# A change to a kernel

A Trainium2 kernel in Tile for eight cores. Each change is traced through the code before it is run; then its result is given, and at the end why.

## The inputs

From the reference program:

~~~python
D_MODEL = 1024
BATCH = 1
SEQ = 512
DEPTH = 1
DEC_BATCH = 1
DEC_SEQ = 512
PAST_LEN = 128
MEM_LEN = 256
MLA_HEADS = 8
QK_NOPE_DIM = 64
QK_ROPE_DIM = 32
V_HEAD_DIM = 64
Q_LORA_RANK = 384
KV_LORA_RANK = 256
MLA_WIDTH = MLA_HEADS * V_HEAD_DIM
FNET_GROUPS = 4
FNET_GROUP_DIM = 128
FNET_WIDTH = FNET_GROUPS * FNET_GROUP_DIM
MIX_WIDTH = MLA_WIDTH + FNET_WIDTH
IN_WIDTH = Q_LORA_RANK + KV_LORA_RANK + QK_ROPE_DIM + FNET_WIDTH
XATTN_HEADS = 4
XATTN_HEAD_DIM = D_MODEL // XATTN_HEADS
D_FF = -(-8 * D_MODEL // (3 * 256)) * 256
ROPE_BASE = 10000.0
Q_BLOCK = 128
NORM_EPS = 1e-6
kernel_name = "hymba_mla_fnet_memory_encoder"
_drawn_inputs = setup_float32
def setup_float32(seed: int = 0) -> dict:
    key = jax.random.key(0)
    ks = jax.random.split(key, 24)
    f32 = jnp.float32
    def w(k, shape, fan_in):
        return jax.random.normal(k, shape, f32) * (fan_in ** -0.5)
    def gain(k, shape):
        return 1.0 + 0.01 * jax.random.normal(k, shape, f32)
    L = DEPTH
    return {
        "x_prompt": jax.random.normal(ks[0], (BATCH, SEQ, D_MODEL), f32),
        "x_sample": jax.random.normal(ks[1], (DEC_BATCH, DEC_SEQ, D_MODEL), f32),
        "mem_prompt": jax.random.normal(ks[2], (BATCH, MEM_LEN, D_MODEL), f32),
        "mem_sample": jax.random.normal(ks[3], (DEC_BATCH, MEM_LEN, D_MODEL), f32),
        "ln_mix_g": gain(ks[4], (L, D_MODEL)),
        "w_in": w(ks[5], (L, D_MODEL, IN_WIDTH), D_MODEL),
        "q_norm_g": gain(ks[6], (L, Q_LORA_RANK)),
        "w_uq": w(ks[7], (L, Q_LORA_RANK, MLA_HEADS * (QK_NOPE_DIM + QK_ROPE_DIM)), Q_LORA_RANK),
        "kv_norm_g": gain(ks[8], (L, KV_LORA_RANK)),
        "w_ukv": w(ks[9], (L, KV_LORA_RANK, MLA_HEADS * (QK_NOPE_DIM + V_HEAD_DIM)), KV_LORA_RANK),
        "w_fnet": w(ks[10], (L, FNET_GROUPS, FNET_GROUP_DIM, FNET_GROUP_DIM), FNET_GROUP_DIM),
        "w_out": w(ks[11], (L, MIX_WIDTH, D_MODEL), MIX_WIDTH),
        "ln_x_g": gain(ks[12], (L, D_MODEL)),
        "mem_norm_g": gain(ks[13], (L, D_MODEL)),
        "w_xq": w(ks[14], (L, D_MODEL, D_MODEL), D_MODEL),
        "w_xkv": w(ks[15], (L, D_MODEL, 2 * D_MODEL), D_MODEL),
        "w_xo": w(ks[16], (L, D_MODEL, D_MODEL), D_MODEL),
        "ln_ffn_g": gain(ks[17], (L, D_MODEL)),
        "w_gate_up": w(ks[18], (L, D_MODEL, 2 * D_FF), D_MODEL),
        "w_down": w(ks[19], (L, D_FF, D_MODEL), D_FF),
        "final_norm_g": gain(ks[20], (D_MODEL,)),
    }
def setup_float32(seed=0):
    import zlib
    import numpy as np
    out = dict(_drawn_inputs(seed))
    spreads = {}
    factors = {'ln_mix_g': 8.0,
     'q_norm_g': 8.0,
     'kv_norm_g': 8.0,
     'ln_x_g': 8.0,
     'mem_norm_g': 8.0,
     'ln_ffn_g': 8.0,
     'final_norm_g': 5.908}
    for name, (base, spread) in spreads.items():
        noise = np.random.default_rng([zlib.crc32(name.encode()), seed]).standard_normal(out[name].shape)
        drawn = base * np.exp(spread * noise) if base else spread * noise
        out[name] = __import__('jax').numpy.asarray(drawn.astype(out[name].dtype))
    for name, factor in factors.items():
        out[name] = (out[name] * factor).astype(out[name].dtype)
    return out
def setup_inputs():
    return {k: jnp.asarray(v).astype(jnp.bfloat16) for k, v in setup_float32(0).items()}
~~~

## The kernel

This version passes the check below. Parts that the changes do not touch are left out, as marked.

~~~python
import numpy as np
from concourse import mybir
import concourse.bass as bass
from concourse.libnrt import PhysicalAddress, get_dma_mask_from_physical, logical_to_physical_core_id
from concourse.kernels.custom_comms.operand import DstId, remote_transfer
BF = mybir.dt.bfloat16
F32 = mybir.dt.float32
F16 = mybir.dt.float16
FR = mybir.dt.float32r
ACTF = mybir.ActivationFunctionType
OP = mybir.AluOpType
AX = mybir.AxisListType
ALL = ("core_a", "core_b", "hbm")
G8 = [list(range(8))]
D, DFF = 1024, 2816
def input_shard_spec():
    return {
        "x_prompt": (None, ALL, None),
        "x_sample": (None, ALL, None),
        "mem_prompt": (None, ("core_b", "hbm"), None),
        "mem_sample": (None, ("core_b", "hbm"), None),
        "w_fnet": (None, ("core_b", "hbm"), None, None),
    }
# ... lines 24 to 29 left out
    sc = 96.0 ** -0.5
# ... lines 31 to 45 left out
def _gather_plan(arm):
    rank = arm.logical % 8
    first = arm.logical - rank
    phys = [logical_to_physical_core_id(first + r, arm.node_id_4 & 1, trn_type="TRN2") for r in range(8)]
    assert phys[rank] == arm.pa.phys, (phys, arm)
    masks = [get_dma_mask_from_physical(p, phys[0]) for p in phys]
    return rank, phys[0], masks[rank], sum(bin(m).count("1") for m in masks[1:])
def kernel(tc, ins, outs):
    nc = tc.nc
# ... lines 55 to 59 left out
    PB = "R p S b t -> S p b R t"
    PA, PG = "R p S f -> S p R f", "R p f -> S p R f"
    with tc.sbuf_pool(name="w", bufs=1) as wp, tc.sbuf_pool(name="act", bufs=1) as ap, \
            tc.sbuf_pool(name="rot", bufs=2) as rp, tc.sbuf_pool(name="slots", bufs=10) as sl, \
            tc.psum_pool(name="ps", bufs=1) as pp:
        def ps(shape, dt=F32):
            return pp.tile(shape, dt, name="mm", bufs=6)
        def pst(shape, dt=F16):
            return pp.tile(shape, dt, name="tp", bufs=2)
        def slot(shape, dt=BF):
            return sl.tile(shape, dt, name="slot")
        def a4(shape, dt):
            return ap.tile(shape, dt, name="a4", bufs=5)
        def a2(shape, dt=F16):
            return ap.tile(shape, dt, name="a2", bufs=10)
        ld = nc.sync.dma_start
        def after(inst, dep):
            tc.add_manual_dep(inst.ins, dep.ins.name, mybir.DependencyInfo(mybir.DependencyClass.Sync, mybir.DependencyReason.DATA), reason="weights behind the exchange")
        warmt = wp.tile([128, 512], BF, name="warmt")
        nc.vector.memset(warmt[:], 1.0)
        ones = warmt[:, 0:128]
        identb = wp.tile([128, 128], BF, name="identb")
        nc.gpsimd.affine_select(identb[:], ones, [[-1, 128]], OP.is_equal, 0.0, base=0, channel_multiplier=1)
        identb = identb[:]
        mhalf = wp.tile([128, 1], F32, name="mhalf")
        nc.gpsimd.memset(mhalf[:], -0.5)
        ones32 = wp.tile([128, 128], F32, name="ones32")
        nc.gpsimd.memset(ones32[:], 1.0)
        tiny = wp.tile([128, 1], F32, name="tiny")
        nc.vector.memset(tiny[:], 1.0)
        nc.scalar.activation(tiny[:], tiny[:], ACTF.Sqrt)
        pairs_ = wp.tile([128, 4, 32], F32, name="pairs")
        nc.gpsimd.memset(pairs_[:], 0.0)
        ident32 = wp.tile([128, 128], F32, name="ident32")
        nc.vector.tensor_copy(ident32[:], identb)
        for i in range(4):
            nc.gpsimd.tensor_copy(pairs_[32 * i:32 * i + 32], ident32[32 * i:32 * i + 32, 32 * i:32 * i + 32].unsqueeze(1).to_broadcast([32, 4, 32]))
        ident = wp.tile([128, 128], F16, name="ident")
        nc.vector.tensor_copy(ident[:], identb)
        ident = ident[:]
        kp = tc.keep_in_program_order
        def warm(n, src=None):
            p = ps([128, 512])
            for _ in range(n):
                kp(nc.tensor.matmul(p[:], lhsT=ones if src is None else src[:, 0:128], rhs=warmt[:], start=True, stop=True))
        def behind(inst, dep):
            tc.add_manual_dep(inst.ins, dep.ins.name, mybir.DependencyInfo(mybir.DependencyClass.NoSync, mybir.DependencyReason.DATA), reason="queue order")
            return inst
        xt = wp.tile([128, D], BF, name="xt")
        ld(out=xt[0:64, :], in_=ins["x_prompt"][0])
        ld(out=xt[64:128, :], in_=ins["x_sample"][0])
        graw1 = wp.tile([8, 128], BF, name="graw1")
        ld(out=graw1[:], in_=ins["ln_mix_g"][0].rearrange("(k p) -> k p", p=128))
# ... lines 113 to 118 left out
        mt = wp.tile([128, D], BF, name="mt")
        ld(out=mt[0:64, :], in_=ins["mem_prompt"][0])
        ld(out=mt[64:128, :], in_=ins["mem_sample"][0])
        rope = wp.tile([128, 3, 64], F32, name="rope")
        ld(out=rope[:], in_=rope_d[bass.ds(pid * 128, 128), :].rearrange("p (a t) -> p a t", a=3))
        ld(out=win_kv[:], in_=w_in[:, :, 384:672])
        graw = wp.tile([29, 128], BF, name="graw")
        goff = {"ln_mix_g": (0, 8)}
        o = 0
        for nme, k in (("mem_norm_g", 8), ("q_norm_g", 3), ("kv_norm_g", 2), ("ln_x_g", 8), ("ln_ffn_g", 8)):
            ld(out=graw[o:o + k, :], in_=ins[nme][0].rearrange("(k p) -> k p", p=128))
            goff[nme] = (8 + o, k)
# ... lines 131 to 137 left out
        small = wp.tile([128, 256], F16, name="small")
        ld(out=small[:], in_=small_d[:, :])
        cosc, sinc = (small[:, i * 128:(i + 1) * 128] for i in range(2))
        wfn = wp.tile([128, 128], BF, name="wfn")
        ld(out=wfn[:], in_=ins["w_fnet"][0, 0])
        w_xkv = ins["w_xkv"][0].rearrange("(k p) n -> p k n", p=128)
        wxk = wp.tile([128, 8, 128], BF, name="wxk")
        wxv = wp.tile([128, 8, 128], BF, name="wxv")
# ... lines 146 to 151 left out
        vT = wp.tile([128, 2, 8, 64], F16, name="vT")
        ur = wp.tile([128, 8, 64], F16, name="ur")
        orv = wp.tile([128, 8, 128], F16, name="orv")
        yr = wp.tile([128, 8, 64], F16, name="yr")
        gT = wp.tile([128, 37], F32, name="gT")
        def gain(nme):
            a, k = goff[nme]
            return gT[:, a:a + k]
        def gmul(out, src, g, n):
            return nc.vector.tensor_tensor(out, src, g.unsqueeze(2).to_broadcast([128, g.shape[1], n]), OP.mult)
        def rstd(parts, n, width):
            ms = rp.tile([128, 1], F32, name="ms")
            if parts.shape[1] > 1:
                nc.vector.tensor_reduce(ms[0:n, :], parts, AX.X, OP.add)
                nc.vector.tensor_scalar(ms[0:n, :], ms[0:n, :], 1.0 / width, 1e-6, OP.mult, OP.add)
            else:
                nc.vector.tensor_scalar(ms[0:n, :], parts, 1.0 / width, 1e-6, OP.mult, OP.add)
            r = rp.tile([128, 1], F32, name="rstd")
            nc.gpsimd.tensor_tensor(r[0:n, :], ms[0:n, :], mhalf[0:n, :], OP.pow)
            return r
        junk = rp.tile([128, D], BF, name="junk", bufs=1)
        with tc.collective(replica_groups=G8, shared_outs=[mTr[:], kfull[:], vT[64:128], qr[:], ur[:]], sems=5) as cc:
# ... lines 174 to 182 left out
            hT = a4([128, 2, 8, 128], F16)
            def split(tmp, dst):
                hi = nc.scalar.copy(dst[:, 0], tmp)
                return hi, nc.vector.tensor_tensor(dst[:, 1], tmp, dst[:, 0], OP.subtract)
            gm = gain("ln_mix_g")
            for j in range(2):
                tmp = rp.tile([128, 4, 128], F32, name="htmp")
                gmul(tmp[:], xtp[:, 4 * j:4 * j + 4, :], gm[:, 4 * j:4 * j + 4], 128)
                hi_, lo_ = split(tmp[:], hT[:, :, 4 * j:4 * j + 4, :])
            xss = rp.tile([128, 1], F32, name="xss")
            nc.scalar.activation(junk[:], xt[:], ACTF.Square, accum_out=xss[:])
            vx = rp.tile([128, 1], F32, name="vx")
            nc.vector.tensor_scalar(vx[:], xss[:], 1.0 / D, 1e-6, OP.mult, OP.add)
            sx = rp.tile([128, 1], F32, name="sx")
            nc.scalar.activation(sx[:], vx[:], ACTF.Sqrt)
            rx = rp.tile([128, 1], F32, name="rx")
            nc.vector.reciprocal(rx[:], sx[:])
            diag = rp.tile([128, 2, 128], F32, name="diag", bufs=1)
            nc.vector.tensor_scalar(diag[:, 0, :], ident32[:], rx[:, 0:1], None, OP.mult)
            nc.vector.tensor_scalar(diag[:, 1, :], ident32[:], vx[:, 0:1], 1e-6, OP.mult, OP.mult)
            last = [None]
            def project(wt, c0, nb, passes, p=None, ms=None):
                p = ps([128, nb, 128]) if p is None else p
                for m in ms or range(nb):
                    for a_ in range(passes):
                        for k in range(8):
                            last[0] = nc.tensor.matmul(p[:, m, :], lhsT=wt[:, k, c0 + m * 128:c0 + (m + 1) * 128], rhs=hT[:, a_, k, :], start=(k == 0 and a_ == 0), stop=(k == 7 and a_ == passes - 1))
                return p
# ... lines 211 to 217 left out
            bc = wp.tile([128, 2, 128], F32, name="bc")
# ... lines 219 to 221 left out
            wq8 = wp.tile([128, 3, 8, 128], BF, name="wq8")
            wkr = wp.tile([128, 8, 128], BF, name="wkr")
            for dst, src_, w in ((0, 256, 32), (32, 256, 32), (64, 272, 16), (80, 256, 16), (96, 272, 16), (112, 256, 16)):
                nc.gpsimd.tensor_copy(wkr[:, :, dst:dst + w], win_kv[:, :, src_:src_ + w])
            mss = rp.tile([128, 1], F32, name="mss")
            behind(nc.scalar.activation(junk[:], mt[:], ACTF.Square, accum_out=mss[:]), hi_)
            rm = rstd(mss[:, :], 128, D)
            mdiag = rp.tile([128, 64], F16, name="mdiag", bufs=1)
# ... lines 230 to 235 left out
            def sqr(p, nb):
                sq = rp.tile([128, 3, 128], BF, name="sq")
                nc.scalar.activation(sq[:, 0:nb, :], p[:], ACTF.Square)
                return sq
            def stats(sq, nb, nm):
                s = ps([128, 128])
                for m in range(nb):
                    nc.tensor.matmul(s[:], lhsT=ones, rhs=sq[:, m, :], start=(m == 0), stop=(m == nb - 1))
                ms = rp.tile([128, 128], F32, name="lms")
                nc.vector.scalar_tensor_tensor(ms[:], s[:], 1.0 / (nb * 128), evB, OP.mult, OP.add)
                sr = rp.tile([128, 128], F32, name="lsr")
                nc.scalar.activation(sr[:], ms[:], ACTF.Sqrt)
                rr = wp.tile([128, 128], F32, name="lr_" + nm)
                nc.vector.reciprocal(rr[:], sr[:])
                return rr
            v2 = lambda t: t.rearrange("p (b t) -> p b t", b=2)
            sqq = sqr(pq, 3)
            cq = wp.tile([128, 2, 3, 128], F16, name="cq")
            ctmp = rp.tile([128, 3, 128], F32, name="ctmp")
# ... lines 255 to 269 left out
            ckv = wp.tile([128, 2, 2, 128], F16, name="ckv")
            ctmp = rp.tile([128, 3, 128], F32, name="ctmp")
# ... lines 272 to 276 left out
            qs = wp.tile([128, 128], F32, name="qs")
# ... lines 278 to 293 left out
            kr1 = rp.tile([128, 128], F32, name="kr1", bufs=1)
            kr2 = rp.tile([128, 128], F32, name="kr2", bufs=1)
# ... lines 296 to 299 left out
            kfin = wp.tile([128, 128], FR, name="kfin")
# ... lines 301 to 313 left out
            iv = cc.remote_dma_broadcast_einops(vT[64:128], vsend[64:128].rearrange("p s (b t) -> p s b t", b=2), remote_sem=sv, rearrange=PB)
            cc.wait_inc(sm_, im, acquire=[mTr[:]])
            cc.wait_inc(sq_, iq, acquire=[qr[:]])
            cc.wait_inc(sk, ik, acquire=[kfull[:]])
            cc.wait_inc(sv, iv, acquire=[vT[64:128]])
            cc.wait_inc(su, iu, acquire=[ur[:]])
        def wload(nme, gate=None):
            t = [slot([128, 4, 1024]) for _ in range(2)]
            s = ins[nme][0].rearrange("(k p) n -> p k n", p=128)
            for k in range(8):
                i = ld(out=t[k // 4][:, k % 4, :], in_=s[:, k, :])
                if gate is not None:
                    after(i, gate)
            return lambda k, sl_: t[k // 4][:, k % 4, sl_]
        after(ld(out=dft[:, 2:4], in_=dft_s[:, 2:4]), gate)
        wout = wload("w_out", gate)
        wgu = wp.tile([128, 8, 704], BF, name="wgu")
        wg = ins["w_gate_up"][0].rearrange("(k p) n -> p k n", p=128)
        kr_, vr_ = slot([128, 8, 512], F16), slot([128, 8, 512], F16)
        with tc.collective(replica_groups=G8, shared_outs=[kr_[:], vr_[:], orv[0:64], yr[:]], sems=4) as cc:
# ... lines 334 to 339 left out
            gmat = wp.tile([128, 256], F16, name="gmat")
# ... lines 341 to 346 left out
            def four1(j):
                p = ps([128, 2, 256])
                for i in range(2):
                    t = 2 * j + i
                    nc.tensor.matmul(p[:, i, :], lhsT=ur[:, 2 * t:2 * t + 2, :].rearrange("p r t -> p (r t)"), rhs=gmat[:], start=True, stop=True)
                nc.vector.tensor_copy(pu[:, 2 * j:2 * j + 2, :], p[:])
# ... lines 353 to 374 left out
            def at_s(n):
                b, i = its[n]
                sp = ps([128, 512])
                kp(nc.tensor.matmul(sp[:], lhsT=qr[:, b, 2 * i:2 * i + 2, :].rearrange("p r t -> p (r t)"), rhs=kfull[:, :, b * 64:b * 64 + 64], start=True, stop=True))
                nm = rp.tile([128, 1], F32, name="nm", bufs=4)
                kp(nc.vector.tensor_reduce(nm[:], sp[:], AX.X, OP.max, negate=True))
                pt = rp.tile([128, 512], F16, name="pt", bufs=3)
                sm = rp.tile([128, 1], F32, name="sm", bufs=4)
                kp(nc.scalar.activation(pt[:], sp[:], ACTF.Exp, bias=nm[:], accum_out=sm[:]))
                st[n] = (pt, sm)
            def at_n(n):
                pt, sm = st[n]
                ri = rp.tile([128, 1], F32, name="ri", bufs=4)
                kp(nc.vector.reciprocal(ri[:], sm[:]))
                pn = rp.tile([128, 512], F16, name="pn", bufs=3)
                kp(nc.vector.tensor_scalar(pn[:], pt[:], ri[:, 0:1], None, OP.mult))
                st[n] = pn
            def at_t(n):
                pn = st[n]
                tp = pst([128, 4, 128])
                for c in range(4):
                    kp(nc.tensor.transpose(tp[:, c, :], pn[:, c * 128:(c + 1) * 128], ident))
                pT = rp.tile([128, 4, 128], F16, name="pT", bufs=3)
                kp((nc.vector.tensor_copy if n % 2 else nc.scalar.copy)(pT[:], tp[:]))
                st[n] = pT
            def at_o(n):
                b, i = its[n]
                pT = st[n]
                op_ = ps([64, 128])
                for c in range(4):
                    kp(nc.tensor.matmul(op_[:], lhsT=vtok[:, b, c, :], rhs=pT[:, c, :], start=(c == 0), stop=(c == 3)))
                st["o"] = kp(nc.scalar.copy(osend[:, 2 * i:2 * i + 2, b, :], op_[:].rearrange("p (s t) -> p s t", s=2)))
            def four2():
                p = ps([128, 512])
                for t in range(4):
                    for a in range(2):
                        kp(nc.tensor.matmul(p[:], lhsT=pu[:, t, a * 128:(a + 1) * 128], rhs=dft[:, t, a * 512:(a + 1) * 512], start=(a == 0 and t == 0), stop=(a == 1 and t == 3)))
                kp(nc.scalar.copy(ysend[:].rearrange("p s t -> p (s t)"), p[:]))
                return cc.remote_dma_broadcast_einops(yr[:], ysend[:], remote_sem=sy, rearrange=PA)
            for n in range(-3, 8):
                if n + 3 < 8:
# ... lines 416 to 422 left out
                if 0 <= n:
                    at_o(n)
            io = cc.remote_dma_broadcast_einops(orv[0:64], osend[:].rearrange("p s b t -> p s (b t)"), remote_sem=so, rearrange=PA)
            i0 = cc.remote_dma_broadcast_einops(kr_[:], kvm[:, 0:512], remote_sem=r0, repeat=PG)
            i1 = cc.remote_dma_broadcast_einops(vr_[:], kvm[:, 512:1024], remote_sem=r1, repeat=PG)
            kvt = cc.triggers[-1]
            cc.wait_inc(r0, i0, acquire=[kr_[:]])
            cc.wait_inc(r1, i1, acquire=[vr_[:]])
            cc.wait_inc(sy, iy, acquire=[yr[:]])
            cc.wait_inc(so, io, acquire=[orv[0:64]])
        wxo = wload("w_xo", kvt)
        for c0, cn, src_ in ((0, 320, 32), (320, 32, 0), (352, 352, DFF)):
            for j in range(2):
                i_ = ld(out=wgu[:, 4 * j:4 * j + 4, c0:c0 + cn], in_=wg[:, 4 * j:4 * j + 4, bass.ds(pid * 352 + src_, cn)])
                after(i_, kvt)
        gfin = wp.tile([128, 256], BF, name="gfin")
        for n in range(4):
            i_ = ld(out=gfin[32 * n:32 * n + 32], in_=ins["final_norm_g"][n * 256:(n + 1) * 256].unsqueeze(0).to_broadcast([32, 256]))
            after(i_, kvt)
        xg = [slot([128, 2, 8, 4, 64], F16) for _ in range(2)]
        wdr = ins["w_down"][0].rearrange("(r x) n -> x r n", x=352)
        wdt = []
        def load_wd(m, gate, rs_=(0, 2, 4, 6)):
            pair = wd_t[m]
            for r in rs_:
                for p0, pn, f0 in (((0, 128, 32 + m * 128),) if m < 2 else ((0, 64, 288), (64, 32, 0))):
                    after(ld(out=pair[r // 4][p0:p0 + pn, r % 4:r % 4 + 2, :], in_=wdr[f0:f0 + pn, r:r + 2, :]), gate)
            if rs_[-1] == 6:
                wdt.append(pair)
        ya = [slot([128, 8, 2, 256]) for _ in range(2)]
        for t in ya:
            nc.gpsimd.memset(t[:], 0.0)
        wd_t = [[slot([128, 4, 1024]) for _ in range(2)] for _ in range(3)]
        yrv = a2([128, 4, 128])
        nc.gpsimd.tensor_copy(yrv[:].rearrange("p g (b t) -> p g b t", b=2), yr[:].rearrange("p (b g) t -> p g b t", b=2))
        ov = orv[0:64].rearrange("p (j two) t -> p j two t", two=2)
        oe = a2([128, 4, 128])
        nc.vector.tensor_copy(oe[0:64], ov[:, :, 0, :])
        nc.vector.tensor_copy(oe[64:128], ov[:, :, 1, :])
        load_wd(0, kvt, (0,))
        x2 = a4([128, D], F32)
        x2h = a2([128, D])
        ss2 = rp.tile([128, 2], F32, name="ss2")
        order = [4, 5, 6, 7, 0, 1, 2, 3]
        halves = [ps([128, 512]) for _ in range(2)]
        for part in range(2):
            for n in range(2):
                p = halves[n]
                cols = slice(n * 512, (n + 1) * 512)
                if part == 0:
                    nc.tensor.matmul(p[:], lhsT=identb, rhs=xt[:, cols], start=True, stop=False)
                for k in order[4 * part:4 * part + 4]:
                    nc.tensor.matmul(p[:], lhsT=(oe[:, k, :] if k < 4 else yrv[:, k - 4]), rhs=wout(k, cols), start=False, stop=(k == 3))
                if part == 1:
                    nc.scalar.copy(x2h[:, cols], p[:])
                    nc.vector.tensor_copy(x2[:, cols], p[:])
        xT = a2([128, 8, 128])
        gx = gain("ln_x_g")
        for j in range(2):
            tp = pst([128, 4, 128])
            for k in range(4):
                nc.tensor.transpose(tp[:, k, :], x2h[:, (4 * j + k) * 128:(4 * j + k + 1) * 128], ident)
            gmul(xT[:, 4 * j:4 * j + 4, :], tp[:], gx[:, 4 * j:4 * j + 4], 128)
        nc.scalar.activation(junk[:], x2h[:], ACTF.Square, accum_out=ss2[:, 0:1])
        r2 = rstd(ss2[:, 0:1], 128, D)
        sc2 = rp.tile([128, 1], F32, name="sc2")
        nc.vector.tensor_scalar(sc2[:], r2[:], 1.0 / 16, None, OP.mult)
        qx = a2([128, 8, 128])
        pxT = a2([128, 8, 128])
        oxT = a2([128, 8, 128])
        sts = {}
        def xq(h):
            p = ps([128, 2, 128])
            for m in range(2):
                for k in range(8):
                    nc.tensor.matmul(p[:, m, :], lhsT=wxqt[h // 2][:, k, (2 * (h % 2) + m) * 128:(2 * (h % 2) + m + 1) * 128], rhs=xT[:, k, :], start=(k == 0), stop=(k == 7))
            nc.scalar.copy(qx[:, 2 * h:2 * h + 2, :], p[:])
        def xs(h):
            sp = ps([128, 256])
            for b in range(2):
                for c in range(2):
                    nc.tensor.matmul(sp[b * 64:b * 64 + 64, :], lhsT=qx[:, 2 * h + c, b * 64:b * 64 + 64], rhs=kr_[:, 2 * h + c, b * 256:b * 256 + 256], start=(c == 0), stop=(c == 1))
            nm = rp.tile([128, 1], F32, name="nm", bufs=4)
            nc.vector.tensor_reduce(nm[:], sp[:], AX.X, OP.max, negate=True)
            nb = rp.tile([128, 1], F32, name="nbx")
            nc.vector.tensor_scalar(nb[:], nm[:], sc2[:, 0:1], None, OP.mult)
            pt = rp.tile([128, 512], F16, name="pt", bufs=3)
            sm = rp.tile([128, 1], F32, name="sm", bufs=4)
            nc.scalar.activation(pt[:, 0:256], sp[:], ACTF.Exp, bias=nb[:], scale=sc2[:, 0:1], accum_out=sm[:])
            ri = rp.tile([128, 1], F32, name="ri", bufs=4)
            nc.vector.reciprocal(ri[:], sm[:])
            pn = rp.tile([128, 512], F16, name="pn", bufs=3)
            nc.vector.tensor_scalar(pn[:, 0:256], pt[:, 0:256], ri[:, 0:1], None, OP.mult)
            sts[h] = pn
        def xt_(h):
            tp = pst([128, 2, 128])
            for m in range(2):
                nc.tensor.transpose(tp[:, m, :], sts[h][:, m * 128:(m + 1) * 128], ident)
            nc.vector.tensor_copy(pxT[:, 2 * h:2 * h + 2, :], tp[:])
        def xo(h):
            p = ps([128, 2, 128])
            for m_ in range(2):
                dd = 2 * h + m_
                for b in range(2):
                    for m in range(2):
                        nc.tensor.matmul(p[:, m_, b * 64:b * 64 + 64], lhsT=vr_[:, dd, (b * 2 + m) * 128:(b * 2 + m + 1) * 128],
                                         rhs=pxT[:, h * 2 + m, b * 64:b * 64 + 64], start=(m == 0), stop=(m == 1))
            nc.scalar.copy(oxT[:, 2 * h:2 * h + 2, :], p[:])
        x3p = [None, None]
        def wo(n, ks):
            for k in ks:
                nc.tensor.matmul(x3p[n][:], lhsT=oxT[:, k, :], rhs=wxo(k, slice(n * 512, (n + 1) * 512)), start=(k == 0), stop=(k == 7))
        xq(0)
        xq(1)
        xs(0)
        xq(2)
        xs(1)
        xt_(0)
        xq(3)
        xs(2)
        xo(0)
        xt_(1)
        xs(3)
        x3p[:] = [ps([128, 512]) for _ in range(2)]
        wo(0, (0, 1))
        xo(1)
        xt_(2)
        wo(1, (0, 1))
        xo(2)
        xt_(3)
        wo(0, (2, 3))
        wo(1, (2, 3))
        xo(3)
        wo(0, (4, 5))
        wo(1, (4, 5))
        x3h = wp.tile([128, D], F16, name="x3h")
        ss3 = rp.tile([128, 2], F32, name="ss3")
        ss4 = rp.tile([128, 4], F32, name="ss4")
        arv = [[wp.tile([128, 8, 64], F16, name=f"arv{b}{m}") for m in range(3)] for b in range(2)]
        rsg = wp.tile([128, 8, 128], F32, name="rsg")
        MB = (128, 128, 96)
        with tc.collective(replica_groups=G8, shared_outs=[xg[0][:], xg[1][:], rsg[:], ya[0][:], ya[1][:], *[t[0:MB[m]] for a in arv for m, t in enumerate(a)]], sems=8) as cc:
            fT = a2([128, 2, 2, 4, 64])
            gf = gain("ln_ffn_g")
            xinc = {}
            for n in range(2):
                p = x3p[n]
                cols = slice(n * 512, (n + 1) * 512)
                wo(n, (6, 7))
                nc.vector.tensor_tensor(x3h[:, cols], p[:], x2[:, cols], OP.add)
                tp = pst([128, 4, 128])
                for k in range(4):
                    kp(nc.tensor.transpose(tp[:, k, :], x3h[:, (4 * n + k) * 128:(4 * n + k + 1) * 128], ident))
                for b in range(2):
                    gmul(fT[:, n, b], tp[:, :, b * 64:b * 64 + 64], gf[:, 4 * n:4 * n + 4], 64)
                    xinc[b, n] = cc.remote_dma_broadcast_einops(xg[b][:, n].rearrange("p r k t -> p r (k t)"), fT[:, n, b].rearrange("p k t -> p (k t)"), remote_sem=cc.sems[b if n == 0 else 2], repeat=PG)
                nc.scalar.activation(junk[:, cols], x3h[:, cols], ACTF.Square, accum_out=ss3[:, n:n + 1])
            warm(7)
            r3 = rstd(ss3[:], 128, D)
            d3 = rp.tile([128, 128], F32, name="d3", bufs=1)
            nc.vector.tensor_scalar(d3[:], ident32[:], r3[:, 0:1], None, OP.mult)
            rp_ = pst([128, 128], F32)
            kp(nc.tensor.matmul(rp_[:], lhsT=ones32[:], rhs=d3[:], start=True, stop=True))
            rs3 = wp.tile([128, 128], F32, name="rs3")
            rsc = nc.scalar.copy(rs3[:], rp_[:])
            ir = cc.remote_dma_broadcast_einops(rsg[:], rs3[:], remote_sem=cc.sems[2], repeat=PG)
            nc.scalar.activation(tiny[:], rs3[:, 0:1], ACTF.Silu, scale=0.0)
            load_wd(0, rsc, (2, 4, 6))
            for b in range(2):
                cc.wait_inc(cc.sems[b], xinc[b, 0], acquire=[xg[b][:, 0]])
            cc.wait_inc(cc.sems[2], xinc[0, 1] + xinc[1, 1] + ir, acquire=[xg[0][:, 1], xg[1][:, 1], rsg[:]])
            GC, UC = (0, 128, 256), (384, 512, 640)
            def gu_mm(b, m, kh, pair):
                ks = range(4 * kh, 4 * kh + 4)
                for k in ks:
                    kp(nc.tensor.matmul(pair[0][:], lhsT=wgu[:, k, GC[m]:GC[m] + 128], rhs=xg[b][:, kh, :, k % 4, :], start=(k == 0), stop=(k == 7)))
                for k in ks:
                    if m < 2:
                        kp(nc.tensor.matmul(pair[1][:], lhsT=wgu[:, k, UC[m]:UC[m] + 128], rhs=xg[b][:, kh, :, k % 4, :], start=(k == 0), stop=(k == 7)))
                    else:
                        for h in range(2):
                            kp(nc.tensor.matmul(pair[1][64 * h:64 * h + 64, 0:4, :], lhsT=wgu[:, k, 640:704], rhs=xg[b][:, kh, 4 * h:4 * h + 4, k % 4, :], start=(k == 0), stop=(k == 7)))
            ainc = [[], []]
            def gu_out(b, m, pair):
                M = MB[m]
                rs = rsg[0:M, :, b * 64:b * 64 + 64]
                gn = rp.tile([128, 8, 64], F16, name="gn", bufs=2)
                nc.vector.tensor_tensor(gn[0:M], pair[0][0:M], rs, OP.mult)
                sg = rp.tile([128, 8, 64], F16, name="sg", bufs=2)
                nc.scalar.activation(sg[0:M], gn[0:M], ACTF.Silu)
                un = rp.tile([128, 8, 64], F16, name="gn", bufs=2)
                if m < 2:
                    nc.vector.tensor_tensor(un[0:M], pair[1][0:M], rs, OP.mult)
                else:
                    nc.vector.tensor_tensor(un[64:96], pair[0][96:128], rsg[96:128, :, b * 64:b * 64 + 64], OP.mult)
                    for h in range(2):
                        q = slice(64 * h, 64 * h + 64)
                        nc.vector.tensor_tensor(un[0:64, 4 * h:4 * h + 4], pair[1][q, 0:4], rsg[q, 4 * h:4 * h + 4, b * 64:b * 64 + 64], OP.mult)
                asend = a2([128, 8, 64])
                am = nc.vector.tensor_tensor(asend[0:M], un[0:M], sg[0:M], OP.mult)
                if b == 0 and m != 1:
                    load_wd(1 if m == 0 else 2, am)
                sem = 3 if b == 0 else (4 if m < 2 else 5)
                ainc[b].append(cc.remote_dma_broadcast_einops(arv[b][m][0:M], asend[0:M], remote_sem=cc.sems[sem], rearrange=PA))
            def new_pair():
                return [ps([128, 8, 64]) for _ in range(2)]
            pairs = [new_pair() for _ in range(3)]
            for kh in range(2):
# ... lines 631 to 634 left out
            def gu1(m):
                pair = new_pair()
                for kh in range(2):
                    gu_mm(1, m, kh, pair)
                gu_out(1, m, pair)
            def resid(b):
                p = [ps([128, 256]) for _ in range(2)]
                for g in range(2):
                    for n in range(4):
                        q = b * 64 + g * 32
                        kp(nc.tensor.matmul(p[g][32 * n:32 * n + 32], lhsT=ident[:, q:q + 32], rhs=x3h[:, n * 256:(n + 1) * 256], start=True, stop=False))
                return p
            def down(b, p, g, m):
                M = MB[m]
                for r in range(8):
                    for n in range(4):
                        kp(nc.tensor.matmul(p[g][32 * n:32 * n + 32], lhsT=arv[b][m][0:M, r, g * 32:g * 32 + 32], rhs=wdt[m][r // 4][0:M, r % 4, n * 256:(n + 1) * 256],
                                            start=False, stop=(m == 2 and r == 7)))
            def squares(b, p, g):
                return nc.scalar.activation(junk[:, 0:256], p[g][:], ACTF.Square, scale=1.0 / 32, accum_out=ss4[:, 2 * b + g:2 * b + g + 1])
            def tail(b, p, g0, ng, sem):
                gs = slice(g0, g0 + ng)
                tot = pst([128, 2], F32)
                kp(nc.tensor.matmul(tot[:, 0:ng], lhsT=pairs_[:].rearrange("p a t -> p (a t)"), rhs=ss4[:, 2 * b + g0:2 * b + g0 + ng], start=True, stop=True))
                yg = a2([128, 2, 256], F32)
                for g in range(ng):
                    kp(nc.vector.tensor_tensor(yg[:, g], p[g0 + g][:], gfin[:], OP.mult))
                ms = rp.tile([128, 2], F32, name="ms2")
                kp(nc.vector.tensor_scalar(ms[:, 0:ng], tot[:, 0:ng], 1e-6, None, OP.add))
                r = rp.tile([128, 2], F32, name="rstd2")
                nc.gpsimd.tensor_tensor(r[:, 0:ng], ms[:, 0:ng], mhalf[:].to_broadcast([128, ng]), OP.pow)
                for g in range(ng):
                    dst = ya[b][:, 0, g0 + g]
                    if g == 0:
                        kp(nc.vector.tensor_scalar(dst, yg[:, g], r[:, g:g + 1], None, OP.mult))
                    else:
                        nc.scalar.activation(dst, yg[:, g], ACTF.Copy, scale=r[:, g:g + 1])
                for arm in tc.SwitchCoreId([mybir.EngineType.Pool], n=256):
                    rank, dst, mask, total = _gather_plan(arm)
                    pa = PhysicalAddress.from_phys(dst)
                    if rank == 0:
                        cc.wait_inc(sem, total, acquire=[ya[b][:, 1:, gs]])
                    else:
                        cc.remote_dma_fused([remote_transfer(
                            dst_ids=[DstId(rid=pa.rid, pnc=pa.pnc)], dma_engine_mask=mask, remote_sem=sem.sem,
                            src=ya[b][:, 0, gs], dst=ya[b][:, rank, gs])])
            gu1(0)
            cc.wait_inc(cc.sems[3], sum(ainc[0]), acquire=[t[0:MB[m]] for m, t in enumerate(arv[0])])
            gu1(1)
            dn0 = resid(0)
# ... lines 685 to 688 left out
            for g in range(2):
                down(0, dn0, g, 2)
                squares(0, dn0, g)
            cc.wait_inc(cc.sems[4], sum(ainc[1][0:2]), acquire=[arv[1][0][:], arv[1][1][:]])
            cc.wait_inc(cc.sems[5], ainc[1][2], acquire=[arv[1][2][0:96]])
            dn1 = resid(1)
            down(1, dn1, 0, 0)
# ... lines 696 to 712 left out
~~~

## The check

Each version is built for the chip and then run in the instruction-level simulator with its race detector on. The run must end, and the outputs must be finite and agree with the reference within bounds. A version can fail by a data race, a semaphore race, a deadlock, NaN or inf, wrong values, a read of memory that it has not written, or a refusal by the build. The simulator fills memory that was never written with NaN and refuses most reads of bytes that still belong to an earlier tile. Tile gives a tile its slot at its first write; tiles of one tag take their slots in the order in which the code first writes them, while other ready work may be reordered; a deadlock over slots is found when the kernel is built.

## Change 1, to the kernel above

~~~diff
--- before.py
+++ after.py
@@ -94,6 +94,9 @@
         nc.vector.tensor_copy(ident32[:], identb)
         for i in range(4):
             nc.gpsimd.tensor_copy(pairs_[32 * i:32 * i + 32], ident32[32 * i:32 * i + 32, 32 * i:32 * i + 32].unsqueeze(1).to_broadcast([32, 4, 32]))
+        pairs2 = wp.tile([128, 2, 64], F32, name="pairs2")
+        for i in range(2):
+            nc.gpsimd.tensor_copy(pairs2[64 * i:64 * i + 64], ident32[64 * i:64 * i + 64, 64 * i:64 * i + 64].unsqueeze(1).to_broadcast([64, 2, 64]))
         ident = wp.tile([128, 128], F16, name="ident")
         nc.vector.tensor_copy(ident[:], identb)
         ident = ident[:]
@@ -430,6 +433,7 @@
             cc.wait_inc(r1, i1, acquire=[vr_[:]])
             cc.wait_inc(sy, iy, acquire=[yr[:]])
             cc.wait_inc(so, io, acquire=[orv[0:64]])
+        kvt = st["o"]
         wxo = wload("w_xo", kvt)
         for c0, cn, src_ in ((0, 320, 32), (320, 32, 0), (352, 352, DFF)):
             for j in range(2):
@@ -453,144 +457,155 @@
         for t in ya:
             nc.gpsimd.memset(t[:], 0.0)
         wd_t = [[slot([128, 4, 1024]) for _ in range(2)] for _ in range(3)]
-        yrv = a2([128, 4, 128])
-        nc.gpsimd.tensor_copy(yrv[:].rearrange("p g (b t) -> p g b t", b=2), yr[:].rearrange("p (b g) t -> p g b t", b=2))
         ov = orv[0:64].rearrange("p (j two) t -> p j two t", two=2)
         oe = a2([128, 4, 128])
         nc.vector.tensor_copy(oe[0:64], ov[:, :, 0, :])
-        nc.vector.tensor_copy(oe[64:128], ov[:, :, 1, :])
+        nc.scalar.copy(oe[64:128], ov[:, :, 1, :])
         load_wd(0, kvt, (0,))
-        x2 = a4([128, D], F32)
-        x2h = a2([128, D])
+        x2h = a2([128, 2, 512])
+        xT = a2([128, 2, 2, 4, 64])
+        qx = a2([128, 2, 8, 64])
+        pxT = a2([128, 2, 2, 2, 128])
+        oxT = a2([128, 2, 8, 64])
+        x3b = wp.tile([128, 2, 512], F16, name="x3b")
         ss2 = rp.tile([128, 2], F32, name="ss2")
-        order = [4, 5, 6, 7, 0, 1, 2, 3]
-        halves = [ps([128, 512]) for _ in range(2)]
-        for part in range(2):
-            for n in range(2):
-                p = halves[n]
-                cols = slice(n * 512, (n + 1) * 512)
-                if part == 0:
-                    nc.tensor.matmul(p[:], lhsT=identb, rhs=xt[:, cols], start=True, stop=False)
-                for k in order[4 * part:4 * part + 4]:
-                    nc.tensor.matmul(p[:], lhsT=(oe[:, k, :] if k < 4 else yrv[:, k - 4]), rhs=wout(k, cols), start=False, stop=(k == 3))
-                if part == 1:
-                    nc.scalar.copy(x2h[:, cols], p[:])
-                    nc.vector.tensor_copy(x2[:, cols], p[:])
-        xT = a2([128, 8, 128])
+        ss3 = rp.tile([128, 2], F32, name="ss3")
+        ss4 = rp.tile([128, 4], F32, name="ss4")
         gx = gain("ln_x_g")
-        for j in range(2):
+        gf = gain("ln_ffn_g")
+        HS = (slice(0, 64), slice(64, 128))
+        px2, px3, r2s, sts = [None, None], [None, None], {}, {}
+        def w_out(b, ks):
+            if ks[0] == 4:
+                px2[b] = ps([128, 512])
+                for n in range(2):
+                    kp(nc.tensor.matmul(px2[b][HS[n]], lhsT=identb[:, HS[b]], rhs=xt[:, n * 512:(n + 1) * 512], start=True, stop=False))
+            for k in ks:
+                for n in range(2):
+                    kp(nc.tensor.matmul(px2[b][HS[n]], lhsT=(oe[:, k, HS[b]] if k < 4 else yr[:, 4 * b + k - 4, :]), rhs=wout(k, slice(n * 512, (n + 1) * 512)), start=False, stop=(k == 3)))
+            if ks[-1] == 3:
+                nc.scalar.copy(x2h[:, b], px2[b][:])
+                nc.scalar.activation(junk[:, 0:512], x2h[:, b], ACTF.Square, scale=1.0 / 32, accum_out=ss2[:, b:b + 1])
+        def to_features(b, src, dst, g):
             tp = pst([128, 4, 128])
             for k in range(4):
-                nc.tensor.transpose(tp[:, k, :], x2h[:, (4 * j + k) * 128:(4 * j + k + 1) * 128], ident)
-            gmul(xT[:, 4 * j:4 * j + 4, :], tp[:], gx[:, 4 * j:4 * j + 4], 128)
-        nc.scalar.activation(junk[:], x2h[:], ACTF.Square, accum_out=ss2[:, 0:1])
-        r2 = rstd(ss2[:, 0:1], 128, D)
-        sc2 = rp.tile([128, 1], F32, name="sc2")
-        nc.vector.tensor_scalar(sc2[:], r2[:], 1.0 / 16, None, OP.mult)
-        qx = a2([128, 8, 128])
-        pxT = a2([128, 8, 128])
-        oxT = a2([128, 8, 128])
-        sts = {}
-        def xq(h):
-            p = ps([128, 2, 128])
-            for m in range(2):
+                kp(nc.tensor.transpose(tp[:, k, :], src[:, b, k * 128:(k + 1) * 128], ident))
+            return [gmul(dst[:, b, n], tp[:, :, HS[n]], g[:, 4 * n:4 * n + 4], 64) for n in range(2)]
+        def row_rstd(ss, b, mul):
+            tot = pst([128, 1], F32)
+            kp(nc.tensor.matmul(tot[:], lhsT=pairs2[:].rearrange("p a t -> p (a t)"), rhs=ss[:, b:b + 1], start=True, stop=True))
+            ms = rp.tile([128, 1], F32, name="ms")
+            nc.vector.tensor_scalar(ms[:], tot[:], 1e-6, mul, OP.add, OP.mult)
+            r = rp.tile([128, 1], F32, name="rstd", bufs=4)
+            nc.gpsimd.tensor_tensor(r[:], ms[:], mhalf[:], OP.pow)
+            return r
+        def xq(b, hp):
+            p = ps([128, 4, 64])
+            for m in range(4):
                 for k in range(8):
-                    nc.tensor.matmul(p[:, m, :], lhsT=wxqt[h // 2][:, k, (2 * (h % 2) + m) * 128:(2 * (h % 2) + m + 1) * 128], rhs=xT[:, k, :], start=(k == 0), stop=(k == 7))
-            nc.scalar.copy(qx[:, 2 * h:2 * h + 2, :], p[:])
-        def xs(h):
+                    kp(nc.tensor.matmul(p[:, m, :], lhsT=wxqt[hp][:, k, m * 128:(m + 1) * 128], rhs=xT[:, b, k // 4, k % 4, :], start=(k == 0), stop=(k == 7)))
+            nc.scalar.copy(qx[:, b, 4 * hp:4 * hp + 4, :], p[:])
+        def xs(b, hp):
             sp = ps([128, 256])
-            for b in range(2):
-                for c in range(2):
-                    nc.tensor.matmul(sp[b * 64:b * 64 + 64, :], lhsT=qx[:, 2 * h + c, b * 64:b * 64 + 64], rhs=kr_[:, 2 * h + c, b * 256:b * 256 + 256], start=(c == 0), stop=(c == 1))
+            for c in range(2):
+                for hh in range(2):
+                    dd = 4 * hp + 2 * hh + c
+                    kp(nc.tensor.matmul(sp[HS[hh]], lhsT=qx[:, b, dd, :], rhs=kr_[:, dd, b * 256:b * 256 + 256], start=(c == 0), stop=(c == 1)))
+            sc = r2s[b][:, 0:1]
             nm = rp.tile([128, 1], F32, name="nm", bufs=4)
             nc.vector.tensor_reduce(nm[:], sp[:], AX.X, OP.max, negate=True)
             nb = rp.tile([128, 1], F32, name="nbx")
-            nc.vector.tensor_scalar(nb[:], nm[:], sc2[:, 0:1], None, OP.mult)
+            nc.vector.tensor_scalar(nb[:], nm[:], sc, None, OP.mult)
             pt = rp.tile([128, 512], F16, name="pt", bufs=3)
             sm = rp.tile([128, 1], F32, name="sm", bufs=4)
-            nc.scalar.activation(pt[:, 0:256], sp[:], ACTF.Exp, bias=nb[:], scale=sc2[:, 0:1], accum_out=sm[:])
+            nc.scalar.activation(pt[:, 0:256], sp[:], ACTF.Exp, bias=nb[:], scale=sc, accum_out=sm[:])
             ri = rp.tile([128, 1], F32, name="ri", bufs=4)
             nc.vector.reciprocal(ri[:], sm[:])
             pn = rp.tile([128, 512], F16, name="pn", bufs=3)
             nc.vector.tensor_scalar(pn[:, 0:256], pt[:, 0:256], ri[:, 0:1], None, OP.mult)
-            sts[h] = pn
-        def xt_(h):
+            sts[b, hp] = pn
+        def xt_(b, hp):
             tp = pst([128, 2, 128])
             for m in range(2):
-                nc.tensor.transpose(tp[:, m, :], sts[h][:, m * 128:(m + 1) * 128], ident)
-            nc.vector.tensor_copy(pxT[:, 2 * h:2 * h + 2, :], tp[:])
-        def xo(h):
-            p = ps([128, 2, 128])
-            for m_ in range(2):
-                dd = 2 * h + m_
-                for b in range(2):
+                kp(nc.tensor.transpose(tp[:, m, :], sts[b, hp][:, m * 128:(m + 1) * 128], ident))
+            nc.vector.tensor_copy(pxT[:, b, hp], tp[:])
+        def xo(b, hp):
+            p = ps([128, 4, 64])
+            for hh in range(2):
+                for m_ in range(2):
+                    dd = 4 * hp + 2 * hh + m_
                     for m in range(2):
-                        nc.tensor.matmul(p[:, m_, b * 64:b * 64 + 64], lhsT=vr_[:, dd, (b * 2 + m) * 128:(b * 2 + m + 1) * 128],
-                                         rhs=pxT[:, h * 2 + m, b * 64:b * 64 + 64], start=(m == 0), stop=(m == 1))
-            nc.scalar.copy(oxT[:, 2 * h:2 * h + 2, :], p[:])
-        x3p = [None, None]
-        def wo(n, ks):
+                        kp(nc.tensor.matmul(p[:, 2 * hh + m_, :], lhsT=vr_[:, dd, (b * 2 + m) * 128:(b * 2 + m + 1) * 128], rhs=pxT[:, b, hp, m, HS[hh]], start=(m == 0), stop=(m == 1)))
+            nc.scalar.copy(oxT[:, b, 4 * hp:4 * hp + 4, :], p[:])
+        def wo(b, ks):
+            if ks[0] == 0:
+                px3[b] = ps([128, 512])
             for k in ks:
-                nc.tensor.matmul(x3p[n][:], lhsT=oxT[:, k, :], rhs=wxo(k, slice(n * 512, (n + 1) * 512)), start=(k == 0), stop=(k == 7))
-        xq(0)
-        xq(1)
-        xs(0)
-        xq(2)
-        xs(1)
-        xt_(0)
-        xq(3)
-        xs(2)
-        xo(0)
-        xt_(1)
-        xs(3)
-        x3p[:] = [ps([128, 512]) for _ in range(2)]
-        wo(0, (0, 1))
-        xo(1)
-        xt_(2)
-        wo(1, (0, 1))
-        xo(2)
-        xt_(3)
-        wo(0, (2, 3))
-        wo(1, (2, 3))
-        xo(3)
-        wo(0, (4, 5))
-        wo(1, (4, 5))
-        x3h = wp.tile([128, D], F16, name="x3h")
-        ss3 = rp.tile([128, 2], F32, name="ss3")
-        ss4 = rp.tile([128, 4], F32, name="ss4")
+                for n in range(2):
+                    kp(nc.tensor.matmul(px3[b][HS[n]], lhsT=oxT[:, b, k, :], rhs=wxo(k, slice(n * 512, (n + 1) * 512)), start=(k == 0), stop=(k == 7)))
+            if ks[-1] == 7:
+                for c in range(2):
+                    cols = slice(c * 256, (c + 1) * 256)
+                    nc.vector.tensor_tensor(x3b[:, b, cols], px3[b][:, cols], x2h[:, b, cols], OP.add)
+                nc.scalar.activation(junk[:, 0:512], x3b[:, b], ACTF.Square, scale=1.0 / 32, accum_out=ss3[:, b:b + 1])
+        w_out(0, [4, 5, 6, 7])
+        w_out(0, [0, 1, 2, 3])
+        w_out(1, [4, 5, 6, 7])
+        to_features(0, x2h, xT, gx)
+        w_out(1, [0, 1, 2, 3])
+        r2s[0] = row_rstd(ss2, 0, 256.0)
+        xq(0, 0)
+        to_features(1, x2h, xT, gx)
+        xq(0, 1)
+        xs(0, 0)
+        r2s[1] = row_rstd(ss2, 1, 256.0)
+        xq(1, 0)
+        xs(0, 1)
+        xq(1, 1)
+        xt_(0, 0)
+        xs(1, 0)
+        xo(0, 0)
+        xt_(0, 1)
+        xs(1, 1)
+        wo(0, [0, 1, 2, 3])
+        xo(0, 1)
+        xt_(1, 0)
+        wo(0, [4, 5, 6, 7])
+        xo(1, 0)
+        xt_(1, 1)
+        wo(1, [0, 1])
         arv = [[wp.tile([128, 8, 64], F16, name=f"arv{b}{m}") for m in range(3)] for b in range(2)]
         rsg = wp.tile([128, 8, 128], F32, name="rsg")
         MB = (128, 128, 96)
         with tc.collective(replica_groups=G8, shared_outs=[xg[0][:], xg[1][:], rsg[:], ya[0][:], ya[1][:], *[t[0:MB[m]] for a in arv for m, t in enumerate(a)]], sems=8) as cc:
             fT = a2([128, 2, 2, 4, 64])
-            gf = gain("ln_ffn_g")
             xinc = {}
-            for n in range(2):
-                p = x3p[n]
-                cols = slice(n * 512, (n + 1) * 512)
-                wo(n, (6, 7))
-                nc.vector.tensor_tensor(x3h[:, cols], p[:], x2[:, cols], OP.add)
-                tp = pst([128, 4, 128])
-                for k in range(4):
-                    kp(nc.tensor.transpose(tp[:, k, :], x3h[:, (4 * n + k) * 128:(4 * n + k + 1) * 128], ident))
-                for b in range(2):
-                    gmul(fT[:, n, b], tp[:, :, b * 64:b * 64 + 64], gf[:, 4 * n:4 * n + 4], 64)
-                    xinc[b, n] = cc.remote_dma_broadcast_einops(xg[b][:, n].rearrange("p r k t -> p r (k t)"), fT[:, n, b].rearrange("p k t -> p (k t)"), remote_sem=cc.sems[b if n == 0 else 2], repeat=PG)
-                nc.scalar.activation(junk[:, cols], x3h[:, cols], ACTF.Square, accum_out=ss3[:, n:n + 1])
-            warm(7)
-            r3 = rstd(ss3[:], 128, D)
-            d3 = rp.tile([128, 128], F32, name="d3", bufs=1)
-            nc.vector.tensor_scalar(d3[:], ident32[:], r3[:, 0:1], None, OP.mult)
-            rp_ = pst([128, 128], F32)
-            kp(nc.tensor.matmul(rp_[:], lhsT=ones32[:], rhs=d3[:], start=True, stop=True))
+            def x3_send(b):
+                to_features(b, x3b, fT, gf)
+                for n in range(2):
+                    xinc[b, n] = cc.remote_dma_broadcast_einops(xg[b][:, n].rearrange("p r k t -> p r (k t)"), fT[:, b, n].rearrange("p k t -> p (k t)"), remote_sem=cc.sems[n if b == 0 else 2], repeat=PG)
+            x3_send(0)
+            wo(1, [2, 3])
+            xo(1, 1)
+            wo(1, [4, 5, 6, 7])
             rs3 = wp.tile([128, 128], F32, name="rs3")
-            rsc = nc.scalar.copy(rs3[:], rp_[:])
+            def rs_rows(b):
+                r3 = row_rstd(ss3, b, 1.0)
+                d3 = rp.tile([128, 64], F32, name="d3")
+                nc.vector.tensor_scalar(d3[0:64], ident32[0:64, 0:64], r3[0:64, 0:1], None, OP.mult)
+                rp_ = pst([128, 64], F32)
+                kp(nc.tensor.matmul(rp_[:], lhsT=ones32[0:64], rhs=d3[0:64], start=True, stop=True))
+                return nc.scalar.copy(rs3[:, HS[b]], rp_[:])
+            rs_rows(0)
+            x3_send(1)
+            warm(2)
+            rsc = rs_rows(1)
             ir = cc.remote_dma_broadcast_einops(rsg[:], rs3[:], remote_sem=cc.sems[2], repeat=PG)
             nc.scalar.activation(tiny[:], rs3[:, 0:1], ACTF.Silu, scale=0.0)
             load_wd(0, rsc, (2, 4, 6))
-            for b in range(2):
-                cc.wait_inc(cc.sems[b], xinc[b, 0], acquire=[xg[b][:, 0]])
-            cc.wait_inc(cc.sems[2], xinc[0, 1] + xinc[1, 1] + ir, acquire=[xg[0][:, 1], xg[1][:, 1], rsg[:]])
+            for n in range(2):
+                cc.wait_inc(cc.sems[n], xinc[0, n], acquire=[xg[0][:, n]])
+            cc.wait_inc(cc.sems[2], xinc[1, 0] + xinc[1, 1] + ir, acquire=[xg[1][:], rsg[:]])
             GC, UC = (0, 128, 256), (384, 512, 640)
             def gu_mm(b, m, kh, pair):
                 ks = range(4 * kh, 4 * kh + 4)
@@ -641,8 +656,7 @@
                 p = [ps([128, 256]) for _ in range(2)]
                 for g in range(2):
                     for n in range(4):
-                        q = b * 64 + g * 32
-                        kp(nc.tensor.matmul(p[g][32 * n:32 * n + 32], lhsT=ident[:, q:q + 32], rhs=x3h[:, n * 256:(n + 1) * 256], start=True, stop=False))
+                        kp(nc.tensor.matmul(p[g][32 * n:32 * n + 32], lhsT=ident[:, 64 * (n // 2) + g * 32:64 * (n // 2) + g * 32 + 32], rhs=x3b[:, b, (n % 2) * 256:(n % 2) * 256 + 256], start=True, stop=False))
                 return p
             def down(b, p, g, m):
                 M = MB[m]
~~~

### Trace

1. Hunks in order.
   - Adds `pairs2` [128,2,64] F32 in `wp`.
   - Rebinds `kvt` to `st["o"]`, the gate of later weight loads.
   - Drops `yrv`, and one `oe` half moves to ScalarE.
   - Rewrites output projection, cross attention and residual per batch `b`, with feature half `n` (or head `hh`) on partition halves `HS`. Tags touched include mm(6), tp(2), a2(10), ms, rstd, nm, pt, sm, ri, pn.
   - `x2` (a4) goes, and `x3h` becomes `x3b`.
   - Rewrites the `xg` sends and `rs3`, semaphores 0, 1, 2. `d3` becomes [128,64].
   - `resid` reads `x3b`.

2. `pairs2`: is any part unwritten? i=0 writes partitions 0-63 and i=1 writes 64-127, each over all 2x64 columns. Value is 1 where p%64 == t, so a matmul with a [128,1] column gives out[64a+t] = ss[t] + ss[64+t]. No memset is needed. GpSimd reads and writes SBUF only.

3. Gate: `kvt = st["o"]`. The last trip n=7 of `at_o` stores `kp(nc.scalar.copy(osend...))` there. `after` needs `.ins.name`. The kernel keeps that result in `st["o"]`. The gate only times the loads; tile dependencies still guard the slots. The copy precedes the loads and depends on none of them.

4. `oe`: source is partitions 0-63, destination 64-127, now on ScalarE. Both starts are quadrant boundaries and the operands are F16 in SBUF. VectorE still writes the disjoint half 0-63.

5. `w_out(0,[4,5,6,7])`: px2[0] is [128,512] F32, one bank. For n=0 and n=1, identb columns 0-63 pick tokens 0-63 of `xt` into partitions 0-63 and 64-127, both start=True. Does the second start clear the first group's bits? The Trainium skill's PSUM page states that the clear covers only the quadrants written; n=0 uses quadrants 0,1 and n=1 uses 2,3. Independent. Then k=4..7 use `yr[:, 4b+k-4, :]`, matching the removed `(b g)` rearrangement; k=0..3 use `oe[:, k, HS[b]]`, stop at k=3. `yr` was acquired by `cc.wait_inc(sy, iy...)`.

6. `to_features`: src partitions are (n,t) and column block k. Transposing gives tp[p,k,64n+t] = feature 512n+128k+p. Gain columns 4n..4n+3 match, and dst[:,b,n] is [128,4,64]. For `xT`, reading [b, k//4, k%4] at k=5 gives n=1, k=1, feature 640+p: correct. Only one input of `gmul` is PSUM.

7. `row_rstd`: Square with scale 1/32 gives sum/1024 per half, and pairs2 adds halves into the mean. (mean+1e-6)*256 to the power -0.5 is rstd/16, the old `sc2`. The result is on both halves, so it fits partitions (hh,t) in `xs`. GpSimd reads `ms` in SBUF; VectorE alone reads `tot`.

8. Tag "rstd" is bufs=4 here, while the remaining `rstd()` call for `rm` uses the pool default 2. Is that refused? The Trainium skill does not say, and no printed line shows such a check. With either depth, lifetimes fit: `rm` ends early, r2s[0] and r2s[1] are two live, and each r3 comes after `xs(1,1)`.

9. `xq(b,hp)`: m=0..3 write column ranges of one bank, each group closing at k=7 before the next opens, so a start's bit clear harms no open sum. m = 2hh+c, and weights `wxqt[hp][:,k,m*128..]` equal the old (2*(h%2)+m). `xs`: c outer, hh inner, dd = 4hp+2hh+c; the two open groups are on disjoint quadrants. For hp=1, hh=1, c=1, dd=7. Keys b*256..+256 match the old slice.

10. `xt_` and `xo`: tp[p,m,64hh+t] is key 128m+p. `xo` takes pxT[:,b,hp,m,HS[hh]] against vr_ at (2b+m)*128, closing after m=1 before the next column range. Output index 2hh+m_ lands in oxT at 4hp+2hh+m_, the old 2h+m_.

11. `wo`: are all oxT blocks written before reads? wo(0,[0..3]) follows xo(0,0); wo(0,[4..7]) follows xo(0,1). wo(1,[0,1]) follows xo(1,0), then [2,3], then xo(1,1), then [4..7]. px3[b] is made at ks[0]==0 and start is at k=0 for each quadrant pair. The final add has px3 in PSUM and x2h in SBUF, columns 0-255 and 256-511, covering x3b[:,b]. The F16 residual replaces F32 `x2`, but its sum was already rounded to F16.

12. Slots. mm: px2[0], px2[1], then short-lived tiles; at most px3[0] or px3[1] stays open beside xo tiles, within 6. tp: every tile has one prompt reader, and the kept TensorE order points only forward, so two suffice. a2: oe, x2h, xT, qx, pxT, oxT, fT are seven, one fewer than before (yrv), though x2h lives longer. asend tiles come after.

13. Tag slot: vr_ is now read inside the collective, by xo(1,1). Could xg wait on it? Live at that point are vr_, wxo 2, ya 2, wd00, xg 2: eight of ten. kr_, wxqt and wout had their last readers earlier. wd_t[0][1] is the ninth; the wd_t[1] pair follows gu_out(0,0), after vr_ and wxo are done. No cycle.

14. Sends: b=0,n=0 on sem 0; b=0,n=1 on sem 1; b=1 both on sem 2 with `ir`. Waits are xinc[0,0], xinc[0,1], and xinc[1,0]+xinc[1,1]+ir, acquiring xg[0][:,0], xg[0][:,1], xg[1] and rsg. No partial count is used on sem 2. Sent source fT[:,b,n] is written by `to_features` just before, 256 columns matching (k t).

15. `rs_rows`: ones32[0:64] with d3[0:64] is K=64 and gives [128,64] with r[t] in every row, stored at HS[b]. Rows 64-127 of d3 are never read. Both halves precede the `ir` send. rsg is read at b*64: consistent.

16. `resid`: n=3, g=1 takes ident columns 96-127, so partitions 96-127 of x3b, half 1, tokens 32-63, columns 256-511: features 768-1023. n=0, g=0 takes columns 0-31. Right.

17. Space: `wp` gains 512 B, rstd at most a little, and d3 at two 256 B buffers equals the old 512 B. The total cannot be formed.

18. No fault follows from the printed lines. The riskiest new accesses are the paired groups on partition halves of one bank, closed by `px2[b][HS[n]]` being on separate quadrants, and the late vr_ read, closed by the count of eight slots. Residual doubt lies in the mixed depth of tag rstd and the space total. The forecast is a pass.

Verdict before the run: it passes the check (chance of passing: 80 in 100).

### Result

The version was refused by the build.

~~~text
AssertionError: In a pool, same tags must have the same bufs, align_bytes and offset, but bufs 4 != 2 or align_bytes 32 != 32 or offset None != None for rstd
~~~

## Trying a fix

Step 8 of the trace named this fault and left it open: in `row_rstd` tag `rstd` asks for bufs 4, against 2, the pool default, in `rstd()`. A repair can give both calls one depth. Two suffices, since only `r2s[0]` and `r2s[1]` live together, and costs no space.

~~~diff
--- before.py
+++ after.py
@@ -497,5 +497,5 @@
             ms = rp.tile([128, 1], F32, name="ms")
             nc.vector.tensor_scalar(ms[:], tot[:], 1e-6, mul, OP.add, OP.mult)
-            r = rp.tile([128, 1], F32, name="rstd", bufs=4)
+            r = rp.tile([128, 1], F32, name="rstd")
             nc.gpsimd.tensor_tensor(r[:], ms[:], mhalf[:], OP.pow)
             return r
~~~

Both printed uses of the tag now take the default depth, so the assertion has nothing to compare unequal. The new risk is a slot wait: the tiles come in the order `rm`, `r2s[0]`, `r2s[1]` and two for `rs_rows`, whose slots are freed after `xs(0, 1)` and `xs(1, 1)`, both traced earlier, so no cycle arises. The 512 bytes of `pairs2`, and any second fault the refusal hid, remain the doubt. Chance of passing: 82 in 100.

The patched version passed the check.

The run confirms that one depth for tag `rstd` lets the version build and pass; the patched version was not run on a chip. The patch cures the fault for the check and gives up only the depth of four in `row_rstd`. A separate name there would keep it. That `rm` frees its slot early rests partly on left-out lines, and no run tested any hunk alone.

## Why change 1 failed

The tile's `name` serves as its tag, and a tag has one set of slots in its pool, so every allocation under it must have the same depth, and one that gives no `bufs` has the pool's default. The rule comes from the build's message. Before the change, the printed `rstd` allocation stood only inside the helper, so every call had the same depth.

On a chip. The build refuses this version, so no program exists and nothing reaches a chip.

The trace in hindsight. Step 8 met the exact pair of lines and asked "Is that refused?". It took the lack of a printed check as leave to go on and argued that lifetimes fit "with either depth". That assumed a tag can have two depths. The printed code points the other way: repeated names carry the same `bufs`, as `nm` and `sm` with 4, `pt` and `pn` with 3, and `gn` with 2 in both of its allocations. The kept `rm = rstd(...)` call showed that the old depth was still in use. Step 18 then left the mismatch as residual doubt behind a forecast of a pass.

Step 8's account of the lifetimes was of use for the repair: it is why the patched version can do with two slots. It could not settle the case, because the refusal concerns the declaration. The same holds for the slot count of step 13.

Step 12 says that every `tp` tile has one reader, but the tile in `to_features` is read by two `gmul` calls, one per `n`. That slip has no part in the refusal.

To carry over. When a change allocates a tile under a name already used in the same pool, compare its `bufs` with every surviving allocation of that name, counting the pool default where none is given. The message asks the same of `align_bytes` and `offset`. A mismatch is refused by the build however well the lifetimes fit.
